# Reordering the convolution-branch output mixer, latent, value and query/key preparation, and overlapping the mixer's last steps with the start of attention

A Trainium2 kernel in Tile, reviewed for correctness before it was run.

## The reference

~~~python
import jax, jax.numpy as jnp
from jax import lax
import numpy as np
D_MODEL = 1024
BATCH = 1
SEQ = 1024
DEPTH = 1
CHUNK = 64
Q_BLOCK = 128
CONV_DIM = D_MODEL // 2
CONV_WIDTH = 3
N_HEADS = 8
NOPE_DIM = 64
ROPE_DIM = 32
V_DIM = 64
Q_LORA = 384
KV_LORA = 256
ROPE_THETA = 10000.0
D_FF = 2816
PLE_DIM = 256
EPS = 1e-6
QK_DIM = NOPE_DIM + ROPE_DIM
SPLIT_SIZES = (CONV_DIM, CONV_DIM, CONV_DIM, Q_LORA, KV_LORA, ROPE_DIM, D_MODEL, D_MODEL)
N_IN = CONV_DIM * 3 + Q_LORA + KV_LORA + ROPE_DIM + 2 * D_MODEL
kernel_name = "hybrid_conv_mla_gated_stream_block"
def _rmsnorm(x, g):
    xf = x.astype(jnp.float32)
    y = xf * lax.rsqrt(jnp.mean(xf * xf, axis=-1, keepdims=True) + EPS)
    return (y * g.astype(jnp.float32)).astype(x.dtype)
def _causal_dwconv3(x, w):
    s = x.shape[1]
    xp = jnp.pad(x, ((0, 0), (CONV_WIDTH - 1, 0), (0, 0)))
    return xp[:, 0:s] * w[0] + xp[:, 1:s + 1] * w[1] + xp[:, 2:s + 2] * w[2]
def _rope(x, positions):
    half = ROPE_DIM // 2
    inv = 1.0 / (ROPE_THETA ** (jnp.arange(half, dtype=jnp.float32) * (2.0 / ROPE_DIM)))
    ang = positions.astype(jnp.float32)[..., None] * inv
    cos = jnp.cos(ang)[:, :, None, :]
    sin = jnp.sin(ang)[:, :, None, :]
    xf = x.astype(jnp.float32)
    x1, x2 = xf[..., :half], xf[..., half:]
    return jnp.concatenate([x1 * cos - x2 * sin, x2 * cos + x1 * sin], axis=-1).astype(x.dtype)
def _chunk_causal_attention(q, k, v):
    bsz, s, h, dqk = q.shape
    nblk = s // Q_BLOCK
    scale = dqk ** -0.5
    k_chunk = jnp.arange(s) // CHUNK
    qb = q.reshape(bsz, nblk, Q_BLOCK, h, dqk).transpose(1, 0, 2, 3, 4)
    kf = k.astype(jnp.float32)
    vf = v.astype(jnp.float32)
    neg = jnp.finfo(jnp.float32).min
    def one_block(args):
        qi, bi = args
        q_chunk = (bi * Q_BLOCK + jnp.arange(Q_BLOCK)) // CHUNK
        mask = k_chunk[None, :] <= q_chunk[:, None]
        sc = jnp.einsum('bqhd,bkhd->bhqk', qi.astype(jnp.float32), kf) * scale
        sc = jnp.where(mask[None, None], sc, neg)
        pr = jax.nn.softmax(sc, axis=-1)
        return jnp.einsum('bhqk,bkhd->bqhd', pr, vf)
    out = lax.map(one_block, (qb, jnp.arange(nblk)))
    return out.transpose(1, 0, 2, 3, 4).reshape(bsz, s, h, v.shape[-1]).astype(v.dtype)
def setup_inputs(seed: int = 0) -> dict:
    key = jax.random.key(seed)
    ks = jax.random.split(key, 32)
    L = DEPTH
    f32 = jnp.float32
    def w(k, shape, fan_in):
        return jax.random.normal(k, shape, f32) * (fan_in ** -0.5)
    def gain(k, shape):
        return 1.0 + 0.05 * jax.random.normal(k, shape, f32)
    x = jax.random.normal(ks[0], (BATCH, SEQ, D_MODEL), f32)
    p = jax.random.normal(ks[1], (DEPTH, BATCH, SEQ, PLE_DIM), f32)
    offset = jax.random.randint(ks[2], (BATCH, 1), 0, 4096, dtype=jnp.int32)
    positions = offset + jnp.arange(SEQ, dtype=jnp.int32)[None, :]
    return {
        "x": x,
        "p": p,
        "positions": positions,
        "g_mix_pre": gain(ks[3], (L, D_MODEL)),
        "w_in": w(ks[4], (L, D_MODEL, N_IN), D_MODEL),
        "conv_a_w": w(ks[5], (L, CONV_WIDTH, CONV_DIM), CONV_WIDTH),
        "w_a_out": w(ks[6], (L, CONV_DIM, D_MODEL), CONV_DIM),
        "g_q_lat": gain(ks[7], (L, Q_LORA)),
        "w_q_up": w(ks[8], (L, Q_LORA, N_HEADS * QK_DIM), Q_LORA),
        "g_kv_lat": gain(ks[9], (L, KV_LORA)),
        "w_kv_up": w(ks[10], (L, KV_LORA, N_HEADS * (NOPE_DIM + V_DIM)), KV_LORA),
        "w_b_out": w(ks[11], (L, N_HEADS * V_DIM, D_MODEL), N_HEADS * V_DIM),
        "w_o": w(ks[12], (L, D_MODEL, D_MODEL), D_MODEL),
        "g_mix_post": gain(ks[13], (L, D_MODEL)),
        "g_ffn_pre": gain(ks[14], (L, D_MODEL)),
        "w_ffn_up": w(ks[15], (L, D_MODEL, 2 * D_FF), D_MODEL),
        "conv_ffn_w": w(ks[16], (L, CONV_WIDTH, 2 * D_FF), CONV_WIDTH),
        "b_ffn_conv": 0.01 * jax.random.normal(ks[17], (L, 2 * D_FF), f32),
        "w_ffn_down": w(ks[18], (L, D_FF, D_MODEL), D_FF),
        "g_ffn_post": gain(ks[19], (L, D_MODEL)),
        "w_ple_proj": w(ks[20], (L, PLE_DIM, D_MODEL), PLE_DIM),
        "w_ple_gate": w(ks[21], (L, D_MODEL, D_MODEL), D_MODEL),
        "g_ple_post": gain(ks[22], (L, D_MODEL)),
    }
def reference(x, p, positions, g_mix_pre, w_in, conv_a_w, w_a_out, g_q_lat, w_q_up,
              g_kv_lat, w_kv_up, w_b_out, w_o, g_mix_post, g_ffn_pre, w_ffn_up,
              conv_ffn_w, b_ffn_conv, w_ffn_down, g_ffn_post, w_ple_proj, w_ple_gate,
              g_ple_post):
    bsz, s, _ = x.shape
    split_pts = list(np.cumsum(SPLIT_SIZES)[:-1])
    h = x
    for i in range(DEPTH):
        u = _rmsnorm(h, g_mix_pre[i])
        z = u @ w_in[i]
        a_b, a_c, a_x, q_lat, kv_lat, k_rope, gate_a, gate_b = jnp.split(z, split_pts, axis=-1)
        ya = a_b * _causal_dwconv3(a_c * a_x, conv_a_w[i])
        ya = ya @ w_a_out[i]
        q = (_rmsnorm(q_lat, g_q_lat[i]) @ w_q_up[i]).reshape(bsz, s, N_HEADS, QK_DIM)
        kv = (_rmsnorm(kv_lat, g_kv_lat[i]) @ w_kv_up[i]).reshape(bsz, s, N_HEADS, NOPE_DIM + V_DIM)
        q_nope, q_pe = q[..., :NOPE_DIM], q[..., NOPE_DIM:]
        k_nope, v = kv[..., :NOPE_DIM], kv[..., NOPE_DIM:]
        q_pe = _rope(q_pe, positions)
        k_pe = _rope(k_rope[:, :, None, :], positions)
        q_full = jnp.concatenate([q_nope, q_pe], axis=-1)
        k_full = jnp.concatenate(
            [k_nope, jnp.broadcast_to(k_pe, (bsz, s, N_HEADS, ROPE_DIM))], axis=-1)
        ob = _chunk_causal_attention(q_full, k_full, v).reshape(bsz, s, N_HEADS * V_DIM)
        yb = ob @ w_b_out[i]
        mixed = jax.nn.sigmoid(gate_a) * ya + jax.nn.sigmoid(gate_b) * yb
        h = h + _rmsnorm(mixed @ w_o[i], g_mix_post[i])
        u2 = _rmsnorm(h, g_ffn_pre[i])
        up = _causal_dwconv3(u2 @ w_ffn_up[i], conv_ffn_w[i]) + b_ffn_conv[i]
        f_gate, f_val = up[..., :D_FF], up[..., D_FF:]
        f = (jax.nn.gelu(f_gate, approximate=True) * f_val) @ w_ffn_down[i]
        h = h + _rmsnorm(f, g_ffn_post[i])
        e = p[i] @ w_ple_proj[i]
        g = jax.nn.sigmoid(h @ w_ple_gate[i])
        h = h + _rmsnorm(e * g, g_ple_post[i])
    return h
_drawn_inputs = setup_inputs
def setup_inputs(seed=0):
    import zlib
    import numpy as np
    out = dict(_drawn_inputs(seed))
    spreads = {}
    factors = {'g_q_lat': 8.0, 'g_kv_lat': 8.0, 'b_ffn_conv': 7.772}
    for name, (base, spread) in spreads.items():
        noise = np.random.default_rng([zlib.crc32(name.encode()), seed]).standard_normal(out[name].shape)
        drawn = base * np.exp(spread * noise) if base else spread * noise
        out[name] = __import__('jax').numpy.asarray(drawn.astype(out[name].dtype))
    for name, factor in factors.items():
        out[name] = (out[name] * factor).astype(out[name].dtype)
    return out
~~~

## The kernel before

This version passed the check below.

~~~python
import math
from contextlib import ExitStack
import concourse.bass as bass
import concourse.tile as tile
from concourse import bass_utils, mybir
from concourse._compat import with_exitstack
from concourse.masks import make_identity
F32 = mybir.dt.float32
F32R = mybir.dt.float32r
I32 = mybir.dt.int32
AF = mybir.ActivationFunctionType
ALU = mybir.AluOpType
AX = mybir.AxisListType
P = 128
S = 1024
HALF = 512
D = 1024
NH = 8
EPS = 1e-6
SCALE = 96 ** -0.5
NEG = -3.0e38
MAGIC = 12582912.0
NFF = 22
NSLOT = 51
QUADS = (9, 13, 17, 21, 25, 29, 34, 38)
NBLK = 7
INV_2PI_BITS = 0x28BE60DB9391054A
def _turn_parts(n):
    parts = []
    v = INV_2PI_BITS
    top = 62
    for i in range(n):
        lo = top - 12 * (i + 1)
        parts.append(float((v >> lo) & 0xFFF) * 2.0 ** (lo - 64))
    return parts
COL = {}
_n = 0
for _name, _cnt in (
    ("g_mix_pre", 8), ("g_q_lat", 3), ("g_kv_lat", 2), ("g_mix_post", 8), ("g_ffn_pre", 8),
    ("g_ffn_post", 8), ("g_ple_post", 8), ("conv_a", 12), ("conv_f", 132), ("b_f", 44),
    ("inv", 1), ("sign", 1),
):
    COL[_name] = _n
    _n += _cnt
NVEC = _n
class Ring:
    def __init__(self, items):
        self.items = list(items)
        self.n = 0
    def __call__(self):
        self.n += 1
        return self.items[(self.n - 1) % len(self.items)]
    def become(self, items):
        k = self.n % len(self.items)
        old = self.items[k:] + self.items[:k]
        self.items = [i for i in items if i not in old] + [i for i in old if i in items]
        self.n = 0
@with_exitstack
def kernel_body(
    ctx: ExitStack,
    tc: tile.TileContext,
    x: bass.AP,
    p: bass.AP,
    pos: bass.AP,
    vec: bass.AP,
    w_ple: bass.AP,
    w_in: bass.AP,
    w_aout: bass.AP,
    w_q: bass.AP,
    w_k: bass.AP,
    w_v: bass.AP,
    w_bout: bass.AP,
    w_o: bass.AP,
    w_up: bass.AP,
    w_down: bass.AP,
    w_gate: bass.AP,
    out: bass.AP,
):
    nc = tc.nc
    V, G, A = nc.vector, nc.gpsimd, nc.scalar
    cpool = ctx.enter_context(tc.tile_pool(name="const", bufs=1))
    apool = ctx.enter_context(tc.tile_pool(name="slots", bufs=1, reuse_waits="tile"))
    tiny = ctx.enter_context(tc.tile_pool(name="tiny", bufs=4))
    pspool = ctx.enter_context(tc.tile_pool(name="ps", bufs=1, space=bass.MemoryType.PSUM))
    dram = ctx.enter_context(tc.tile_pool(name="dram", bufs=1, space=bass.MemoryType.DRAM))
    psum = pspool.tile([P, 8 * HALF], F32, name="psum")
    held = [(None, None)] * NSLOT
    quad_of = {b + j: (b, j) for b in QUADS for j in range(4)}
    def slot(i, dt):
        b, j = quad_of.get(i, (i, None))
        if held[b][0] != dt:
            n = S if j is None else 4 * S
            held[b] = (dt, apool.tile([P, n], dt, tag=f"s{b}", name=f"s{b}"))
        t = held[b][1]
        return t if j is None else t[:, j * S : (j + 1) * S]
    def several(slots, dt, h):
        b, j = quad_of[slots[0]]
        slot(slots[0], dt)
        v = held[b][1].rearrange("p (k h n) -> p k h n", k=4, h=2)
        return v[:, j : j + len(slots), h, :]
    def f32(i):
        return slot(i, F32)
    def f32r(i):
        return slot(i, F32R)
    def hs(h):
        return slice(h * HALF, (h + 1) * HALF)
    def single(i, h):
        return f32(i)[:, hs(h)]
    def singles(*slots):
        return [(i, h) for i in slots for h in range(2)]
    def parts(i):
        return f32r(i)[:, hs(0)], f32r(i)[:, hs(1)]
    def f(ap):
        return ap.bitcast(F32)
    def bank(i, n=1):
        return psum[:, i * HALF : (i + n) * HALF]
    vecs = cpool.tile([P, NVEC], F32, name="vecs")
    ones = cpool.tile([P, P], F32, name="ones")
    ident = cpool.tile([P, P], F32, name="ident")
    V.memset(ones, 1.0)
    make_identity(nc, ident)
    def col(name, i=0):
        c = COL[name] + i
        return vecs[:, c : c + 1]
    d_e = dram.tile([8, P, S], F32, name="d_e")
    d_l = dram.tile([6, P, S], F32, name="d_l")
    d_yp = dram.tile([4, P, S], F32, name="d_yp")
    d_ya = dram.tile([8, P, S], F32, name="d_ya")
    d_sg = dram.tile([16, P, S], F32, name="d_sg")
    d_h1 = dram.tile([8, P, S], F32, name="d_h1")
    d_z = dram.tile([NFF, P, S], F32, name="d_z")
    d_f = dram.tile([NFF, P, S], F32, name="d_f")
    d_v = dram.tile([NH, P, 8, P], F32, name="d_v")
    d_trig = dram.tile([2, P, P], F32, name="d_trig")
    wblk = Ring(range(NBLK))
    last = []
    def split(src, hi, lo, eng=None):
        A.copy(hi, src)
        last.append((eng or V).tensor_sub(lo, src, f(hi)))
        return last[-1]
    def block(src, eng=None, dst=None):
        n = src.shape[1]
        hi, lo = parts(wblk() if dst is None else dst)
        split(src, hi[:, :n], lo[:, :n], eng or G)
        return hi, lo
    def wide(src, eng, at=(None, None)):
        hi, lo = (f32r(wblk() if i is None else i) for i in at)
        split(src, hi, lo, eng)
        return [(hi[:, hs(i)], lo[:, hs(i)]) for i in range(2)]
    def load_w(src, raws, cols=1024, dst=(None, None), eng=None):
        raw = f32(raws())
        nc.sync.dma_start(raw[:, :cols], src)
        return [block(raw[:, c : min(c + HALF, cols)], eng, d) for c, d in zip(range(0, cols, HALF), dst)]
    def load_all(w, raws, others):
        where = [None] * NBLK + list(others)
        return [load_w(w[c], raws, dst=where[2 * c : 2 * c + 2]) for c in range(8)]
    def wide_all(w, raws, others):
        where, ws = [None] * NBLK + list(others), []
        for c in range(8):
            raw = f32(raws())
            nc.sync.dma_start(raw, w[c])
            ws.append(wide(raw, V, where[2 * c : 2 * c + 2]))
        return ws
    def linear(out_ps, w, wc, X, half, cs=None, start=True, stop=True):
        n = len(X)
        cs = cs or slice(0, HALF)
        for a, (pw, px) in enumerate(((0, 0), (1, 0), (0, 1))):
            for k in range(n):
                c = wc + k * P
                nc.tensor.matmul(
                    out_ps,
                    w[c // HALF][pw][:, c % HALF : c % HALF + P],
                    X[k][half][px][:, cs],
                    start=start and a == 0 and k == 0,
                    stop=stop and a == 2 and k == n - 1,
                )
    def rstd(acc, dim, sb, rb, n=HALF):
        nb = n // P
        sums, R = bank(sb)[:, :nb], bank(rb)[:, :n]
        for j in range(nb):
            nc.tensor.matmul(
                sums[:, j : j + 1], acc[:, j * P : (j + 1) * P], ones[:, 0:1], start=True, stop=True
            )
        v, t, r = (tiny.tile([P, 4], F32, tag=f"rs_{x}", name=f"rs_{x}")[:, :nb] for x in "vtr")
        V.tensor_scalar(v, sums, 1.0 / dim, EPS, op0=ALU.mult, op1=ALU.add)
        A.activation(t, v, AF.Sqrt)
        V.reciprocal(r, t)
        V.tensor_mul(t, r, r)
        V.tensor_mul(t, t, v)
        V.tensor_scalar(t, t, -0.5, 1.5, op0=ALU.mult, op1=ALU.add)
        V.tensor_mul(r, r, t)
        for j in range(nb):
            nc.tensor.transpose(R[:, j * P : (j + 1) * P], r[:, j : j + 1].to_broadcast([P, P]), ident)
        return R
    def square_sum(acc, src, accs, sqs):
        n = src.shape[1]
        at = (accs if acc is None else sqs)()
        sq = (single(*at) if isinstance(at, tuple) else bank(at))[:, :n]
        A.activation(sq, src, AF.Square)
        if acc is None:
            return sq
        V.tensor_add(acc, acc, sq)
        return acc
    def x_blocks(u, slots):
        names = ("B11", "B21", "B22", "T2", "T3", "T1", "T4")
        where = {n: slots[4 * i : 4 * i + 4] for i, n in enumerate(names)}
        B, ends = {}, {}
        def operand(name, k0, h, n=2):
            B[name] = [parts(i) for i in where[name]]
            if where[name][0] not in quad_of:
                n = 1
            for i in range(0, 4, n):
                if n == 1:
                    ends[name] = split(single(u[k0 + i], h), *B[name][i], V)
                else:
                    to, of = where[name][i : i + n], u[k0 + i : k0 + i + n]
                    ends[name] = split(several(of, F32, h), several(to, F32R, 0), several(to, F32R, 1), V)
        def first():
            operand("B11", 0, 0)
            operand("B21", 4, 0)
        def sub(dst, a, b):
            d, a_, b_ = (several(u[k : k + 4], F32, h) for k, h in (dst, a, b))
            return V.tensor_sub(d, a_, b_)
        def second():
            b11, b12, b21, b22 = (0, 0), (0, 1), (4, 0), (4, 1)
            operand("B22", 4, 1)
            sub(b11, b12, b11)
            sub(b12, b22, b12)
            sub(b22, b22, b11)
            operand("T2", 4, 1)
            ends["sum"] = sub(b21, b21, b22)
        def third(w=None):
            with ExitStack() as after:
                for i in (ends["sum"], ends["T2"], *([w["end"]] if w else [])):
                    after.enter_context(tc.issue_after(i.ins))
                operand("T3", 0, 1)
                operand("T1", 0, 0)
                operand("T4", 4, 0)
            return ends["T4"].ins
        return B, first, second, third
    def prod(pt, w, blk):
        for a, (pw, px) in enumerate(((0, 0), (1, 0), (0, 1))):
            for k in range(4):
                nc.tensor.matmul(
                    pt, w[pw][:, k * P : (k + 1) * P], blk[k][px],
                    start=a == 0 and k == 0, stop=a == 2 and k == 3,
                )
    def first_row(src, B, raws, banks, d11, m1, add=False):
        raw = f32(raws())
        nc.sync.dma_start(raw, src)
        w = wide(raw, V)
        b1, b2 = bank(banks()), bank(banks())
        prod(b1, w[0], B["B11"])
        A.copy(m1, b1)
        prod(b2, w[1], B["B21"])
        if add:
            V.tensor_add(d11, d11, b2)
        else:
            A.copy(d11, b2)
    def weights(src0, src1, raws, early=False, who=(V, G, G, G)):
        r0, r1 = f32(raws()), f32(raws())
        nc.sync.dma_start(r1, src1)
        nc.sync.dma_start(r0, src0)
        a11, a12, a21, a22 = r0[:, hs(0)], r0[:, hs(1)], r1[:, hs(0)], r1[:, hs(1)]
        w = {}
        if not early:
            w["A11"], w["A12"] = wide(r0, who[0])
        w["A22"] = block(a22, who[1])
        who[2].tensor_add(a22, a21, a22)
        w["S3 made"] = who[3].tensor_sub(a21, a11, a21)
        V.tensor_sub(a11, a22, a11)
        V.tensor_sub(a12, a12, a11)
        w["S2"], w["S4"] = wide(r0, V)
        w["S3"], w["S1"] = wide(r1, V)
        w["end"] = last[-1]
        return w
    def pair(w, B, banks, out0, out1, hooks=(), add=None):
        d11, d12, d21, d22 = out0[:, hs(0)], out0[:, hs(1)], out1[:, hs(0)], out1[:, hs(1)]
        half = add == "half"
        add = None if half else add
        def times(a, b):
            pt = bank(banks())
            prod(pt, w[a], B[b])
            return pt
        m1, u3 = (d12, d22 if half else d21) if add is None else add
        u2 = m1
        if "A11" in w:
            A.copy(m1, times("A11", "B11"))
            V.tensor_add(d11, times("A12", "B21"), m1)
        else:
            with tc.issue_after(w["S3 made"].ins):
                G.tensor_add(d11, d11, m1)
        V.tensor_add(u2, times("S2", "T2"), m1)
        V.tensor_add(u3, times("S3", "T3"), u2)
        if half:
            G.tensor_add(d21, d21, u3)
        if add is not None:
            for d, u_ in ((d22, u3), (d21, u3), (d12, u2)):
                G.tensor_add(d, d, u_)
        pt = times("S1", "T1")
        for hook in hooks[:1]:
            hook()
        V.tensor_add(d22, u3 if add is None else d22, pt)
        V.tensor_add(d12, d12, pt)
        V.tensor_add(d21, d21, times("A22", "T4"))
        pt = times("S4", "B22")
        for hook in hooks[1:]:
            hook()
        V.tensor_add(d12, d12, pt)
    raws = Ring([7, 8, 42, 43])
    mm = Ring(range(6))
    SS, RB = 6, 7
    u = [*range(38, 42), *range(34, 38)]
    ps, rw = [f32(raws()) for _ in range(2)], [f32(raws()) for _ in range(2)]
    pX = [[None, None] for _ in range(2)]
    wple = [[None, None] for _ in range(2)]
    def load_p(h):
        for k in range(2):
            nc.sync.dma_start(ps[k][:, hs(h)], p[k * P : (k + 1) * P, hs(h)])
    def load_wple(c, i):
        nc.sync.dma_start(rw[c][:, hs(i)], w_ple[c][:, hs(i)])
    def load_x(h, ks):
        for k in ks:
            nc.sync.dma_start(single(u[k], h), x[k * P : (k + 1) * P, hs(h)])
    def split_p(h):
        for k in range(2):
            pX[k][h] = parts(21 + 2 * h + k)
            split(ps[k][:, hs(h)], *pX[k][h], V)
    load_p(0)
    load_wple(0, 0)
    A.dma_start(vecs, vec)
    load_x(0, range(4))
    load_wple(0, 1)
    load_x(0, range(4, 8))
    load_p(1)
    for i in range(2):
        load_wple(1, i)
    load_x(1, range(8))
    split_p(0)
    for i in range(2):
        wple[0][i] = block(rw[0][:, hs(i)], V if i == 0 else G)
    split_p(1)
    for i in range(2):
        wple[1][i] = block(rw[1][:, hs(i)], G)
    sqs, accs = Ring(singles(44)), Ring(singles(45))
    es = Ring(range(29, 33))
    B, first, second, third = x_blocks(u, [*range(9, 33), *range(38, 42)])
    for h in range(2):
        acc = None
        for k in range(8):
            acc = square_sum(acc, single(u[k], h), accs, sqs)
        R = rstd(acc, D, SS, RB)
        for k in range(8):
            t = single(u[k], h)
            V.scalar_tensor_tensor(t, t, col("g_mix_pre", k), R, op0=ALU.mult, op1=ALU.mult)
        if h == 0:
            first()
        e_ = [f32(es()) for _ in range(4)]
        for hh in range(2):
            for i in range(4):
                pt = bank(mm())
                linear(pt, wple[h], i * 2 * P, pX, hh)
                A.copy(e_[i][:, hs(hh)], pt)
        for i in range(4):
            A.dma_start(d_e[4 * h + i], e_[i])
    wblk.become([*range(NBLK), 33, 50])
    def gate_weights(i, early=False, who=(V, G, G, G)):
        return weights(w_in[17 + 2 * i], w_in[18 + 2 * i], raws, early, who)
    def gate_pair(i, o, o2, early=False, hooks=(), w=None):
        pair(w or gate_weights(i, early), B, mm, f32(o), f32(o2), hooks)
        for j, o_ in enumerate((o, o2)):
            for h in range(2):
                A.activation(single(o_, h), single(o_, h), AF.Sigmoid)
            A.dma_start(d_sg[2 * i + j], f32(o_))
    early, spilled = [47, 48, 45, 49], (0, 1, 6, 7)
    for n, i in enumerate([*spilled, *range(2, 6)]):
        o = f32(early[n % 4])
        first_row(w_in[17 + 2 * i], B, raws, mm, o[:, hs(0)], o[:, hs(1)])
        if i in spilled:
            nc.sync.dma_start(d_z[i], o)
    second()
    w = gate_weights(2, True, (V, V, V, V))
    behind = third(w)
    others = Ring([44, 46])
    def spilled_pair(i, o, hooks=()):
        nc.sync.dma_start(f32(o), d_z[i])
        gate_pair(i, o, others(), True, hooks)
    for n, i in enumerate(range(2, 6)):
        if n:
            with tc.issue_after(behind):
                w = gate_weights(i, True, (V, V, V, V) if n == 1 else (V, G, G, G))
        gate_pair(i, early[n], others(), True, w=w)
    for i in range(2):
        spilled_pair(i, early[i])
    def rotary_tables():
        tb = iter(range(11))
        def tt():
            i = next(tb)
            return f32(36 + i // 8)[:, (i % 8) * P : (i % 8 + 1) * P]
        posi = tt().bitcast(I32)
        A.dma_start(posi, pos)
        ang, ahr, al, r1, big, small, y, sn, cs = (tt() for _ in range(9))
        V.tensor_copy(ang, posi)
        V.tensor_scalar_mul(ang, ang, col("inv"))
        ah = tiny.tile([P, P], F32R, name="ah", bufs=1)
        V.tensor_copy(ah, ang)
        V.tensor_copy(ahr, f(ah))
        V.tensor_sub(al, ang, ahr)
        c = _turn_parts(5)
        def frac_of(dst, a, part):
            V.tensor_scalar(r1, a, part, MAGIC, op0=ALU.mult, op1=ALU.add)
            V.tensor_scalar(r1, r1, MAGIC, None, op0=ALU.subtract)
            V.scalar_tensor_tensor(dst, a, part, r1, op0=ALU.mult, op1=ALU.subtract)
        def frac(t_):
            V.tensor_scalar(r1, t_, MAGIC, MAGIC, op0=ALU.add, op1=ALU.subtract)
            V.tensor_sub(t_, t_, r1)
        frac_of(big, ahr, c[0])
        frac(big)
        for a, part in ((ahr, c[1]), (al, c[0])):
            frac_of(y, a, part)
            V.tensor_add(big, big, y)
        frac(big)
        frac_of(small, ahr, c[2])
        frac_of(y, al, c[1])
        V.tensor_add(small, small, y)
        for a, part in ((al, c[2]), (ahr, c[3]), (al, c[3]), (ahr, c[4])):
            V.scalar_tensor_tensor(small, a, part, small, op0=ALU.mult, op1=ALU.add)
        V.tensor_add(big, big, small)
        frac(big)
        V.tensor_scalar(y, big, -1.0, None, op0=ALU.mult)
        V.tensor_max(y, y, big)
        V.tensor_scalar(y, y, -1.0, 0.25, op0=ALU.mult, op1=ALU.add)
        V.tensor_scalar(big, big, 0.49999997, -0.49999997, op0=ALU.min, op1=ALU.max)
        A.activation(sn, big, AF.Sin, scale=2.0 * math.pi)
        A.activation(cs, y, AF.Sin, scale=2.0 * math.pi)
        A.dma_start(d_trig[0], cs)
        A.dma_start(d_trig[1], sn)
    def conv3(dst, src, ws, bias=None):
        w0, w1, w2 = ws
        if bias is None:
            A.activation(dst, src, AF.Copy, scale=w2)
        else:
            A.activation(dst, src, AF.Identity, bias=bias, scale=w2)
        for i, w in ((1, w1), (2, w0)):
            V.scalar_tensor_tensor(dst[:, i:], src[:, : S - i], w, dst[:, i:], op0=ALU.mult, op1=ALU.add)
    for g in range(2):
        ys = [34, 35]
        v, e = f32(47), f32(48)
        for j in range(2):
            ct = 2 * g + j
            pair(weights(w_in[4 + ct], w_in[8 + ct], raws), B, mm, v, e)
            V.tensor_mul(v, v, e)
            conv3(f32(ys[j]), v, [col("conv_a", ct * 3 + i) for i in range(3)])
        if g == 0:
            rotary_tables()
        pair(weights(w_in[2 * g], w_in[2 * g + 1], raws), B, mm, v, e)
        for j, z in ((1, e), (0, v)):
            V.tensor_mul(f32(ys[j]), f32(ys[j]), z)
            A.dma_start(d_yp[2 * g + j], f32(ys[j]))
    outs = Ring([47, 48, 34])
    Rs = {}
    for grp, dim, pairs in (("kv", 256, ((3, 4),)), ("q", 384, ((0, 1), (2, 5)))):
        acc = [None, None]
        for k0, k1 in pairs:
            o = outs(), outs()
            w1 = w_in[12 + k1] if k1 < 5 else w_in[33]
            pair(weights(w_in[12 + k0], w1, raws), B, mm, f32(o[0]), f32(o[1]))
            for k, o_ in zip((k0, k1), o):
                A.dma_start(d_l[k], f32(o_))
                if k < 5:
                    for h in range(2):
                        acc[h] = square_sum(acc[h], single(o_, h), accs, sqs)
        for h in range(2):
            R = rstd(acc[h], dim, SS, RB)
            Rs[grp, h] = single(35 if grp == "kv" else 36, h)
            A.copy(Rs[grp, h], R)
    outs = Ring([47, 48, 34, 44])
    yX = [[None, None] for _ in range(4)]
    w_ao = []
    def mixer_in():
        for k, i in enumerate(range(9, 13)):
            nc.sync.dma_start(f32(i), d_yp[k])
        for k, i in enumerate(range(9, 13)):
            for h in range(2):
                yX[k][h] = parts((25 if h == 0 else 29) + k)
                split(single(i, h), *yX[k][h], V if h else G)
    def mixer_load():
        w_ao.append(load_w(w_aout[len(w_ao)], raws))
    others = outs
    for i in (6, 7):
        spilled_pair(i, outs(), (mixer_in, mixer_load) if i == 7 else ())
    raws = Ring([7, 8])
    wblk.become(range(NBLK))
    lraw = Ring([46, 45, 47])
    lops = Ring([*range(9, 17), 48, 49])
    sas = Ring([40, 41])
    vss = Ring([17, 18])
    lX = [[None, None] for _ in range(5)]
    T = [f32(34), f32(37)]
    qfs, wqs = Ring(singles(45)), Ring([47, 44])
    Qs = Ring([19, 20, 17, 18])
    KE = [[21], [22]]
    KO = [[23, 46], [24]]
    def mixer_out(ft, h):
        pt = bank(mm())
        linear(pt, w_ao[ft // 2], (ft % 2) * 4 * P, yX, h)
        V.tensor_mul(sa[-1][:, hs(h)], sa[-1][:, hs(h)], pt)
        if h:
            A.dma_start(d_ya[ft], sa[-1])
    def latent(k, grp, g, i):
        l = f32(lraw())
        nc.sync.dma_start(l, d_l[k])
        for h in range(2):
            t = l[:, hs(h)]
            V.scalar_tensor_tensor(t, t, col(g, i), Rs[grp, h], op0=ALU.mult, op1=ALU.mult)
            lX[k][h] = parts(lops())
            split(t, *lX[k][h], G)
    def rotary_key():
        trig, kr = f32(38), f32(39)
        for g in range(8):
            src = d_trig[g // 2 % 2].rearrange("(b f) c -> f b c", f=16)
            nc.sync.dma_start(trig[g * 16 : (g + 1) * 16, :].rearrange("f (b c) -> f b c", b=8), src)
        nc.sync.dma_start(kr, d_l[5])
        V.tensor_scalar_mul(trig, trig, col("sign"))
        V.tensor_mul(kr, kr, trig)
        for odd, t in enumerate(T):
            a, z = (0, 64) if odd else (64, 0)
            V.tensor_scalar_mul(t[a : a + 64], trig[a : a + 64], SCALE)
            G.memset(t[z : z + 64], SCALE)
        for a in range(0, P, 64):
            A.copy(trig[a : a + 32], kr[a + 32 : a + 64])
            A.copy(trig[a + 32 : a + 64], kr[a : a + 32])
        G.tensor_add(kr, kr, trig)
        for slots, a in ((KE, 64), (KO, 0)):
            for h in range(2):
                for i in slots[h]:
                    hi, lo = parts(i)
                    split(kr[a : a + 64, hs(h)], hi[a : a + 64], lo[a : a + 64])
    def value(tt_):
        pt = bank(mm())
        h, o = tt_ // 4, (tt_ % 4) * P
        n = 0
        for part, pw in ((0, 0), (0, 1), (1, 0)):
            for k in range(2):
                nc.tensor.matmul(
                    pt, lX[3 + k][h][part][:, o : o + P], wv[k][pw], start=n == 0, stop=n == 5,
                )
                n += 1
        vs = f32r(vss()).rearrange("p (a b d) -> p a b d", b=2, d=P)
        src = pt.rearrange("p (a b d) -> p a b d", b=2, d=64)
        for i, (hi_, lo_) in enumerate(((0, 64), (64, 0))):
            split(src[:, :, i, :], vs[:, :, i, hi_ : hi_ + 64], vs[:, :, i, lo_ : lo_ + 64])
        nc.sync.dma_start(
            d_v[:, :, tt_, :].rearrange("h p d -> p h d"), f(vs.rearrange("p a b d -> p (a b) d"))
        )
    wq = {}
    def query_load(hd):
        if hd < NH:
            raw = single(7, hd % 2)[:, :384]
            nc.sync.dma_start(raw, w_q[hd])
            wq[hd] = [block(raw, None, wqs())]
    def query(hd, h, banks):
        if hd == NH:
            return
        pt = bank(banks())
        linear(pt, wq[hd], 0, lX[0:3], h)
        t = single(*qfs())
        V.tensor_mul(t, pt, T[hd % 2][:, hs(h)])
        q = Qs()
        split(t, *parts(q), G)
        Q[hd, h] = q
    def key(pr, h, banks):
        if pr == NH // 2:
            return
        pt = bank(banks())
        linear(pt, wk, pr * 2 * P, lX[3:5], h)
        for odd, slots in enumerate((KE[h], KO[h])):
            i = slots[pr % len(slots)]
            a = 64 * odd
            hi, lo = parts(i)
            split(pt[a : a + 64], hi[a : a + 64], lo[a : a + 64])
            K[2 * pr + odd, h] = i
    Q, K = {}, {}
    for k in (3, 4):
        latent(k, "kv", "g_kv_lat", k - 3)
    wv = load_w(w_v, raws, dst=(44, 45))
    sa = []
    extra = {
        2: lambda: [latent(k, "q", "g_q_lat", k) for k in range(3)],
        4: rotary_key,
        13: lambda: key(0, 0, mm),
        14: lambda: [query(0, h, mm) for h in range(2)],
    }
    extra.update({5 + t: (lambda t=t: value(t)) for t in range(8)})
    for n in range(16):
        if n % 4 == 0 and n < 12:
            mixer_load()
        if n % 2 == 0:
            sa.append(f32(sas()))
            nc.sync.dma_start(sa[-1], d_sg[n // 2])
        mixer_out(n // 2, n % 2)
        if n == 3:
            wk = load_w(w_k, raws, dst=(50, 33))
        if n == 11:
            query_load(0)
        if n in extra:
            extra[n]()
    oX = [[None, None] for _ in range(4)]
    mX = [[None, None] for _ in range(8)]
    oslots = range(25, 33)
    zt = [parts(42), parts(43)]
    vts = Ring([0, 1])
    prr = Ring([5, 8, 38, 39, 40, 41])
    tts = Ring([4, 2, 3, 6])
    ops = Ring(singles(35) + [(36, 0)])
    obs = Ring([f32(36)[:, HALF + i * 256 : HALF + (i + 1) * 256] for i in range(2)])
    sbk, tpb, pob = Ring(range(4)), Ring([4, 5, 6]), Ring([7])
    for pair_ in zt:
        for t in pair_:
            G.memset(f(t[:, 256:384]), 0.0)
    def scores(hd, b):
        prs = []
        for i in (2 * b, 2 * b + 1):
            n = P * (i + 1)
            if n > HALF and sbk.n % 2:
                sbk()
            st_ = bank(sbk(), 2 if n > HALF else 1)
            if n > HALF:
                sbk()
            h, o = i // 4, (i % 4) * P
            q = parts(Q[hd, h])
            for part_q, part_k in ((0, 0), (0, 1), (1, 0)):
                for kh in range((n + HALF - 1) // HALF):
                    lo_ = kh * HALF
                    w_ = max(min(n - lo_, HALF), 256)
                    nc.tensor.matmul(
                        st_[:, lo_ : lo_ + w_],
                        q[part_q][:, o : o + P],
                        parts(K[hd, kh])[part_k][:, 0:w_],
                        start=part_q == 0 and part_k == 0,
                        stop=part_q == 1,
                    )
            V.memset(st_[0:64, n - 64 : n], NEG)
            nm, sm, ri = (tiny.tile([P, 1], F32, tag=x_, name=x_) for x_ in ("nm", "sm", "ri"))
            V.reduce_max(nm, st_[:, 0:n], axis=AX.X, negate=True)
            pr = f32(prr())
            A.activation(pr[:, 0:n], st_[:, 0:n], AF.Exp, bias=nm, accum_out=sm)
            V.reciprocal(ri, sm)
            (V if n <= 256 else G).tensor_scalar(pr[:, 0:n], pr[:, 0:n], ri, 1.0, op0=ALU.mult, op1=ALU.mult)
            prs.append(pr)
        return prs
    def weighted(hd, b, prs, vt, o):
        po = bank(pob())
        def times_v(kp, th, tl):
            for kk in range(2):
                kt = 2 * kp + kk
                for t_, part in ((th, 0), (tl, 1)):
                    nc.tensor.matmul(
                        po[:, 0:256], vt[:, kt, :], t_[:, kk * 256 : (kk + 1) * 256],
                        start=kt == 0 and part == 0, stop=kt == 2 * b + 1 and part == 1,
                    )
        for kp in range(b + 1):
            pt = bank(tpb())
            for kk in range(2):
                kt = 2 * kp + kk
                for qi in range(2):
                    c0 = (kk * 2 + qi) * P
                    if kt <= 2 * b + qi:
                        nc.tensor.transpose(pt[:, c0 : c0 + P], prs[qi][:, kt * P : (kt + 1) * P], ident)
            if kp == b:
                th, tl = zt[b % 2]
                split(pt[:, 0:256], th[:, 0:256], tl[:, 0:256])
                split(pt[:, 384:512], th[:, 384:512], tl[:, 384:512])
            else:
                th, tl = parts(tts())
                split(pt, th, tl)
            if kp:
                times_v(kp - 1, *z)
            z = th, tl
        times_v(b, *z)
        oh = obs()
        a, z = (64, 0) if hd % 2 else (0, 64)
        A.copy(oh[a : a + 64], po[z : z + 64, 0:256])
        V.tensor_add(o[b // 2][a : a + 64, (b % 2) * 256 : (b % 2 + 1) * 256], po[a : a + 64, 0:256], oh[a : a + 64])
    steps = [(hd, b) for hd in range(NH) for b in range(4)]
    nxt = scores(0, 0)
    for n, (hd, b) in enumerate(steps):
        if b == 0:
            query_load(hd + 1)
            vt = f32r(vts()).rearrange("p (t d) -> p t d", d=P)
            nc.sync.dma_start(f(vt), d_v[hd])
            if hd % 2 == 0:
                key(hd // 2, 1, tpb)
                opair = [single(*ops()) for h in range(2)]
        prs, nxt = nxt, scores(*steps[n + 1]) if n + 1 < len(steps) else None
        if b == 1 and hd % 2:
            key((hd + 1) // 2, 0, tpb)
        if b in (1, 2):
            query(hd + 1, b - 1, tpb)
        weighted(hd, b, prs, vt, opair)
        if b == 3 and hd % 2:
            for h in range(2):
                oX[hd // 2][h] = parts(oslots[hd - 1 + h])
                split(opair[h], *oX[hd // 2][h])
    mm = Ring(range(4))
    mg = Ring(range(42, 51))
    for ft in range(8):
        if ft % 2 == 0:
            w = load_w(w_bout[ft // 2], raws)
        ya, sb = f32(mg()), f32(mg())
        nc.sync.dma_start(ya, d_ya[ft])
        nc.sync.dma_start(sb, d_sg[8 + ft])
        for h in range(2):
            ya_, sb_ = ya[:, hs(h)], sb[:, hs(h)]
            pt = bank(mm())
            linear(pt, w, (ft % 2) * 4 * P, oX, h)
            V.tensor_mul(sb_, sb_, pt)
            V.tensor_add(ya_, ya_, sb_)
            mX[ft][h] = parts(9 + 8 * h + ft)
            split(ya_, *mX[ft][h])
    u = [*range(38, 42), *range(34, 38)]
    wos = load_all(w_o, raws, range(25, 34))
    sqs, accs, accs2 = Ring([5, 6]), Ring(singles(47)), Ring(singles(49))
    xrs = Ring(singles(42, 43))
    sbk, rbk = Ring([4]), Ring([7])
    B, first, second, third = x_blocks(u, [*range(9, 33), *range(38, 42)])
    for h in range(2):
        acc = None
        for ft in range(8):
            pt = bank(mm())
            linear(pt, wos[ft], 0, mX, h)
            A.copy(single(u[ft], h), pt)
            acc = square_sum(acc, pt, accs, sqs)
        R = rstd(acc, D, sbk(), rbk())
        acc = None
        for k in range(8):
            xr = single(*xrs())
            nc.sync.dma_start(xr, x[k * P : (k + 1) * P, hs(h)])
            y = single(u[k], h)
            V.scalar_tensor_tensor(y, y, col("g_mix_post", k), R, op0=ALU.mult, op1=ALU.mult)
            G.tensor_add(y, y, xr)
            nc.sync.dma_start(d_h1[k, :, hs(h)], y)
            acc = square_sum(acc, y, accs2, sqs)
        R = rstd(acc, D, sbk(), rbk())
        for k in range(8):
            y = single(u[k], h)
            V.scalar_tensor_tensor(y, y, col("g_ffn_pre", k), R, op0=ALU.mult, op1=ALU.mult)
        if h == 0:
            first()
        else:
            second()
    wblk.become([*range(NBLK), 45, 50])
    free = [48, 49, 34, 35, 36, 37]
    tps = Ring([4, 6])
    order = [*range(16, NFF), *range(16)]
    rows = [order[n] for n in (1, 3, 5, 7, 8, 10, 11, 13, 14, 16, 18, 20)]
    early = dict(zip(rows[:4], (44, 33, 46, 47)))
    spilled = rows[4:]
    for n, j in enumerate([*spilled, *early]):
        z0 = f32([*early.values()][n % 4])
        first_row(w_up[j], B, raws, mm, z0[:, hs(0)], z0[:, hs(1)])
        if j in spilled:
            nc.sync.dma_start(d_z[j], z0)
    raws = Ring([42, 43, 7, 8])
    mm = Ring(range(4))
    def up_weights(j):
        return weights(w_up[j], w_up[NFF + j], raws, j in rows, (V, V, V, V) if j in order[:2] else (G, G, G, G))
    w = up_weights(order[0])
    behind = third(w)
    def up(j, w):
        z0 = early[j] if j in early else free.pop(0)
        if j in spilled:
            nc.sync.dma_start(f32(z0), d_z[j])
        z1 = free.pop(0)
        pair(w, B, mm, f32(z0), f32(z1))
        return j, z0, z1
    def gated(j, z0, z1, fo=None):
        cv = []
        for z, ti in ((z0, j), (z1, NFF + j)):
            t = bank(tps(), 2)
            conv3(t, f32(z), [col("conv_f", ti * 3 + i) for i in range(3)], col("b_f", ti))
            cv.append(t)
        fo = fo or free.pop(0)
        A.activation(f32(fo), cv[0], AF.Gelu_apprx_tanh)
        V.tensor_mul(f32(fo), f32(fo), cv[1])
        nc.sync.dma_start(d_f[j], f32(fo))
        free.extend([z0, z1, fo])
    before = up(order[0], w)
    for j in order[1:]:
        with tc.issue_after(behind):
            w = up_weights(j)
        now = up(j, w)
        gated(*before)
        before = now
    extra = [i for i in free if i not in quad_of][:2]
    free = [i for i in free if i not in extra]
    yacc = [*free[:6], *before[1:]]
    extra = [42, 43, *extra]
    def tail_tiles(h, slots, fraw, after=None):
        fX = [[None, None] for _ in range(6)]
        for k in range(6):
            raw = single(*fraw())
            nc.sync.dma_start(raw, d_f[16 + k, :, hs(h)])
            fX[k][h] = parts(slots[k])
            with tc.issue_after(after) if after else ExitStack():
                split(raw, *fX[k][h], V)
        return fX
    def down(fX, h, o, w16, w20):
        pt = bank(mm())
        linear(pt, w16, (o % 2) * HALF, fX[:4], h, stop=False)
        linear(pt, w20, (o % 4) * 256, fX[4:], h, start=False)
        y = single(yacc[o], h)
        if h:
            V.tensor_add(y, y, pt)
        else:
            A.copy(y, pt)
    def tail_weights(c):
        raw = f32(raws())
        nc.sync.dma_start(raw, w_down[c])
        return wide(raw, V)
    def down_tail(fX, h, hooks={}):
        for o in range(8):
            if o % 4 == 0:
                w20 = tail_weights(20 + o // 4)
            if o % 2 == 0:
                w16 = tail_weights(16 + o // 2)
            down(fX, h, o, w16, w20)
            hooks.get(o, lambda: None)()
    plans = (
        (range(29, 33), range(38, 42), [9, 17, 13, 25, 21, 0, 29]),
        (range(38, 42), range(9, 13), [17, 21, 25, 0, 29, 13, 38]),
    )
    def blocks_of(g):
        u = [*plans[g][0], *plans[g][1]]
        for k in range(8):
            nc.sync.dma_start(f32(u[k]), d_f[8 * g + k])
        starts = plans[g][2]
        return x_blocks(u, [i for a in starts for i in (range(a, a + 4) if a else extra)])
    fX = tail_tiles(0, [*range(21, 25), *extra[2:]], Ring(singles(*yacc[2:5])))
    B, first, second, third = blocks_of(0)
    first()
    down_tail(fX, 0, {3: lambda: gated(*before, fo=before[2])})
    splits = last[-1]
    wblk.become(range(NBLK))
    m1s = [single(*i) for i in singles(45, 50)]
    u3s = singles(12)
    mm = Ring(range(6))
    ends = {}
    for g in range(2):
        if g:
            B, first, second, third = blocks_of(1)
            first()
        raws = Ring([7, 8] if g else [7, 8, 45, 50])
        for i in range(4):
            d11 = single(yacc[2 * i], 0)
            first_row(w_down[8 * g + 2 * i], B, raws, mm, d11, m1s[i] if g else single(yacc[2 * i], 1), True)
        def down_weights(i):
            return weights(w_down[8 * g + 2 * i], w_down[8 * g + 2 * i + 1], raws, True, (V, V, V, V))
        w = down_weights(0)
        with ExitStack() if g else tc.issue_after(splits.ins):
            second()
        third(w if g == 0 else None)
        raws = Ring([10, 11, 7, 8] if g else [45, 50, 7, 8])
        for i in range(4):
            if i:
                w = down_weights(i)
            ends[i] = w["end"].ins
            pair(
                w, B, mm, f32(yacc[2 * i]), f32(yacc[2 * i + 1]),
                add=(m1s[i], single(*u3s[i % 2])) if g else "half",
            )
    fX = tail_tiles(1, [*range(17, 23)], Ring(singles(9)), ends[3])
    hrs = Ring(singles(12, 9))
    sqs, accs = Ring([6, 7]), Ring(singles(50))
    hX = [[None, None] for _ in range(8)]
    h_ends = {}
    hslots = [*range(29, 33), *range(13, 17)], range(17, 25)
    SS, RB = 6, 7
    def second_residual(h):
        acc = None
        for k in range(8):
            acc = square_sum(acc, single(yacc[k], h), accs, sqs)
        R = rstd(acc, D, SS, RB)
        for k in range(8):
            hr = single(*hrs())
            nc.sync.dma_start(hr, d_h1[k, :, hs(h)])
            y = single(yacc[k], h)
            V.scalar_tensor_tensor(y, y, col("g_ffn_post", k), R, op0=ALU.mult, op1=ALU.mult)
            (G if k % 2 else V).tensor_add(hr, hr, y)
            hX[k][h] = parts(hslots[h][k])
            end = split(hr, *hX[k][h], V if k % 2 else G)
            if k == 6:
                h_ends[h] = end.ins
    second_residual(0)
    down_tail(fX, 1)
    second_residual(1)
    mm, sqs = Ring(range(4)), Ring([4, 5])
    sbk, rbk = Ring([6]), Ring([7])
    ers, ors = Ring(singles(10, 11)), Ring(singles(42, 12, 9, 7, 8))
    wgs = wide_all(w_gate, raws, [*range(25, 29), 43, *range(38, 42)])
    for h, o, n in ((0, 0, 512), (1, 0, 256), (1, 256, 256)):
        acc = None
        cs = slice(o, o + n)
        base = h * HALF + o
        for ft in range(8):
            er = single(*ers())[:, :n]
            nc.sync.dma_start(er, d_e[ft, :, base : base + n])
            pt = bank(mm())[:, :n]
            linear(pt, wgs[ft], 0, hX, h, cs)
            g_ = single(yacc[ft], h)[:, cs]
            A.activation(g_, pt, AF.Sigmoid)
            V.tensor_mul(g_, g_, er)
            acc = square_sum(acc, g_, accs, sqs)
        R = rstd(acc, D, sbk(), rbk(), n)
        for k in range(8):
            o_ = single(*ors())[:, :n]
            g_ = single(yacc[k], h)[:, cs]
            hi, lo = hX[k][h]
            with tc.issue_after(h_ends[h]):
                G.tensor_add(o_, f(hi[:, cs]), f(lo[:, cs]))
            V.scalar_tensor_tensor(g_, g_, col("g_ple_post", k), R, op0=ALU.mult, op1=ALU.mult)
            (G if k in (0, 2, 4) else V).tensor_add(o_, o_, g_)
            (nc.sync if k % 2 else A).dma_start(out[k * P : (k + 1) * P, base : base + n], o_)
_INV_FREQ_BITS = [
    0x3F800000, 0x3F0FF59A, 0x3EA1E89B, 0x3E361887, 0x3DCCCCCD, 0x3D6655C2, 0x3D0186E3, 0x3C91AD39,
    0x3C23D70A, 0x3BB8449C, 0x3B4F3E38, 0x3AE91528, 0x3A83126F, 0x3A136A16, 0x39A5CB60, 0x393A7753,
]
def _layout(inputs):
    import numpy as np
    a = {k: np.asarray(v) for k, v in inputs.items()}
    def blocks(w, per):
        K, Fo = w.shape
        t = w.reshape(K // P, P, Fo // P // per, per, P).transpose(2, 1, 3, 0, 4)
        return np.ascontiguousarray(t).reshape(Fo // P // per, P, per * K)
    def cols(v):
        return v.reshape(-1, P).T
    def cols3(w):
        return w.reshape(3, -1, P).transpose(2, 1, 0).reshape(P, -1)
    def swapped(w):
        return np.concatenate([w, w[..., 16:], w[..., :16]], axis=-1)
    w_in = a["w_in"][0]
    w_q = a["w_q_up"][0].reshape(384, 8, 96)
    nope, rot = w_q[:, :, :64], swapped(w_q[:, :, 64:])
    w_q = np.concatenate(
        [np.concatenate([(nope, rot), (rot, nope)][i % 2], axis=2)[:, i] for i in range(8)], axis=1
    )
    w_kv = a["w_kv_up"][0].reshape(256, 8, 128)
    down = a["w_ffn_down"][0]
    w_kr = np.tile(swapped(w_in[:, 2176:2208]), 2)
    inv = np.array(_INV_FREQ_BITS, np.uint32).view(np.float32)
    sign = np.array([1.0] * 32 + [-1.0] * 16 + [1.0] * 16, np.float32)
    vec = np.concatenate(
        [
            cols(a["g_mix_pre"][0]), cols(a["g_q_lat"][0]), cols(a["g_kv_lat"][0]), cols(a["g_mix_post"][0]),
            cols(a["g_ffn_pre"][0]), cols(a["g_ffn_post"][0]), cols(a["g_ple_post"][0]),
            cols3(a["conv_a_w"][0]), cols3(a["conv_ffn_w"][0]), cols(a["b_ffn_conv"][0]),
            np.tile(inv, 8)[:, None], np.tile(sign, 2)[:, None],
        ],
        axis=1,
    )
    return {
        "x": a["x"][0].T,
        "p": a["p"][0, 0].T,
        "pos": np.repeat(a["positions"].reshape(8, P), 16, axis=0),
        "vec": vec,
        "w_ple": blocks(a["w_ple_proj"][0], 4),
        "w_in": np.concatenate([blocks(w_in[:, :2176], 1), blocks(w_in[:, 2208:], 1), blocks(w_kr, 1)], axis=0),
        "w_aout": blocks(a["w_a_out"][0], 2),
        "w_q": blocks(w_q, 1),
        "w_k": blocks(w_kv[:, :, :64].reshape(256, 512), 4)[0],
        "w_v": w_kv[:, :, 64:].reshape(2, P, 512).transpose(1, 0, 2).reshape(P, 1024),
        "w_bout": blocks(a["w_b_out"][0], 2),
        "w_o": blocks(a["w_o"][0], 1),
        "w_up": blocks(a["w_ffn_up"][0], 1),
        "w_down": np.concatenate(
            [blocks(down[:1024], 1), blocks(down[1024:2048], 1), blocks(down[2048:2560], 2), blocks(down[2560:], 4)],
            axis=0,
        ),
        "w_gate": blocks(a["w_ple_gate"][0], 1),
    }
_INS = [
    "x", "p", "pos", "vec", "w_ple", "w_in", "w_aout", "w_q", "w_k", "w_v", "w_bout", "w_o",
    "w_up", "w_down", "w_gate",
]
_OUTS = [((1024, 1024), "float32")]
def kernel(**inputs):
    import numpy as _np
    import concourse.bacc as _bacc
    import concourse.tile as _tile
    from concourse import mybir as _mybir
    from concourse.bass_utils import run_bass_kernel_spmd as _run
    inputs = _layout(inputs)
    nc = _bacc.Bacc("TRN2", target_bir_lowering=False, num_devices=1)
    arrays, args = {}, []
    for name in _INS:
        a = _np.ascontiguousarray(inputs[name])
        arrays[f"in_{name}_dram"] = a
        args.append(nc.dram_tensor(f"in_{name}_dram", a.shape, _mybir.dt.from_np(a.dtype), kind="ExternalInput").ap())
    for i, (shape, dtype) in enumerate(_OUTS):
        dt = _mybir.dt.from_np(_np.dtype(dtype))
        args.append(nc.dram_tensor(f"out_{i}_dram", shape, dt, kind="ExternalOutput").ap())
    with _tile.TileContext(nc, schedule_with_timeline_sim=True) as tc:
        kernel_body(tc, *args)
    r = _run(nc, [arrays], core_ids=[0])
    got = r.results[0]["out_0_dram"]
    return _np.ascontiguousarray(got.T).reshape(1, 1024, 1024)
~~~

## The change

The convolution branch's output projection is gated and spilled in sixteen half-tile steps, interleaved with preparing latents, values, queries and keys for attention. The change starts values, the first query and the first key earlier, and prefetches each gate tile one feature tile ahead through a ring of three slots. The last three mixer steps move into the start of attention, so the tensor engine has work while the first softmax runs. Staging slots and the last weight block's destination are chosen so that these longer lifetimes fit, and the rotary key's low-part subtraction moves to GpSimd.

~~~diff
--- before.py
+++ after.py
@@ -484,17 +484,17 @@
             for h in range(2):
                 yX[k][h] = parts((25 if h == 0 else 29) + k)
                 split(single(i, h), *yX[k][h], V if h else G)
     def mixer_load():
-        w_ao.append(load_w(w_aout[len(w_ao)], raws))
+        w_ao.append(load_w(w_aout[len(w_ao)], raws, dst=(6, 3) if len(w_ao) == 3 else (None, None)))
     others = outs
     for i in (6, 7):
         spilled_pair(i, outs(), (mixer_in, mixer_load) if i == 7 else ())
     raws = Ring([7, 8])
     wblk.become(range(NBLK))
-    lraw = Ring([46, 45, 47])
+    lraw = Ring([46, 45, 47, 46, 47])
     lops = Ring([*range(9, 17), 48, 49])
-    sas = Ring([40, 41])
+    sas = Ring([40, 41, 43])
     vss = Ring([17, 18])
     lX = [[None, None] for _ in range(5)]
     T = [f32(34), f32(37)]
     qfs, wqs = Ring(singles(45)), Ring([47, 44])
@@ -503,11 +503,11 @@
     KO = [[23, 46], [24]]
     def mixer_out(ft, h):
         pt = bank(mm())
         linear(pt, w_ao[ft // 2], (ft % 2) * 4 * P, yX, h)
-        V.tensor_mul(sa[-1][:, hs(h)], sa[-1][:, hs(h)], pt)
+        V.tensor_mul(sa[ft][:, hs(h)], sa[ft][:, hs(h)], pt)
         if h:
-            A.dma_start(d_ya[ft], sa[-1])
+            A.dma_start(d_ya[ft], sa[ft])
     def latent(k, grp, g, i):
         l = f32(lraw())
         nc.sync.dma_start(l, d_l[k])
         for h in range(2):
@@ -534,9 +534,9 @@
         for slots, a in ((KE, 64), (KO, 0)):
             for h in range(2):
                 for i in slots[h]:
                     hi, lo = parts(i)
-                    split(kr[a : a + 64, hs(h)], hi[a : a + 64], lo[a : a + 64])
+                    split(kr[a : a + 64, hs(h)], hi[a : a + 64], lo[a : a + 64], G)
     def value(tt_):
         pt = bank(mm())
         h, o = tt_ // 4, (tt_ % 4) * P
         n = 0
@@ -586,26 +586,33 @@
     wv = load_w(w_v, raws, dst=(44, 45))
     sa = []
     extra = {
         2: lambda: [latent(k, "q", "g_q_lat", k) for k in range(3)],
-        4: rotary_key,
-        13: lambda: key(0, 0, mm),
-        14: lambda: [query(0, h, mm) for h in range(2)],
+        11: lambda: [query(0, h, mm) for h in range(2)],
+        12: lambda: key(0, 0, mm),
     }
-    extra.update({5 + t: (lambda t=t: value(t)) for t in range(8)})
-    for n in range(16):
+    extra.update({3 + t: (lambda t=t: value(t)) for t in range(2, 8)})
+    extra[3] = lambda: value(0)
+    extra[4] = lambda: [value(1), rotary_key()]
+    def mixer_gate(ft):
+        sa.append(f32(sas()))
+        nc.sync.dma_start(sa[-1], d_sg[ft])
+    def mixer_step(n):
         if n % 4 == 0 and n < 12:
             mixer_load()
-        if n % 2 == 0:
-            sa.append(f32(sas()))
-            nc.sync.dma_start(sa[-1], d_sg[n // 2])
+        if n % 2 == 0 and n < 14:
+            mixer_gate(n // 2 + 1)
         mixer_out(n // 2, n % 2)
         if n == 3:
-            wk = load_w(w_k, raws, dst=(50, 33))
-        if n == 11:
+            wk.extend(load_w(w_k, raws, dst=(50, 33)))
+        if n == 8:
             query_load(0)
         if n in extra:
             extra[n]()
+    wk = []
+    mixer_gate(0)
+    for n in range(13):
+        mixer_step(n)
     oX = [[None, None] for _ in range(4)]
     mX = [[None, None] for _ in range(8)]
     oslots = range(25, 33)
     zt = [parts(42), parts(43)]
@@ -682,9 +689,12 @@
         a, z = (64, 0) if hd % 2 else (0, 64)
         A.copy(oh[a : a + 64], po[z : z + 64, 0:256])
         V.tensor_add(o[b // 2][a : a + 64, (b % 2) * 256 : (b % 2 + 1) * 256], po[a : a + 64, 0:256], oh[a : a + 64])
     steps = [(hd, b) for hd in range(NH) for b in range(4)]
+    mm = Ring(range(4, 7))
+    mixer_step(13)
     nxt = scores(0, 0)
+    mixer_step(14)
     for n, (hd, b) in enumerate(steps):
         if b == 0:
             query_load(hd + 1)
             vt = f32r(vts()).rearrange("p (t d) -> p t d", d=P)
@@ -692,8 +702,10 @@
             if hd % 2 == 0:
                 key(hd // 2, 1, tpb)
                 opair = [single(*ops()) for h in range(2)]
         prs, nxt = nxt, scores(*steps[n + 1]) if n + 1 < len(steps) else None
+        if n == 0:
+            mixer_step(15)
         if b == 1 and hd % 2:
             key((hd + 1) // 2, 0, tpb)
         if b in (1, 2):
             query(hd + 1, b - 1, tpb)
~~~

## The check

The check is the build for the chip, then a run in the instruction-level simulator with its race detector on. The run must end, and the outputs must be finite and agree with the reference within bounds. The ways it can end:

A. it passes
B. a data race: two accesses to the same memory (SBUF, PSUM or DRAM) that nothing orders, a PSUM bank conflict among them
C. a semaphore race: a wait that different increments can meet, or an increment or clear that is not ordered with a wait and can change what the wait sees
D. deadlock or hang: instructions wait on each other for ever, whether the build finds the cycle, the simulator stops, or the run times out
E. NaN or inf turns up in an output or on the way
F. wrong values: finite, but they differ from the reference by more than the check allows
G. a read of memory that was never written or still holds another tile's data, or an access out of bounds
H. the build refuses the kernel: no space, an operand or instruction that the hardware rules do not allow, or a check of the builder such as low-precision accumulation
I. the chip stops the program with an error

## The review, before the run

**Last mixer weights (least trusted).** `dst=(6, 3) if len(w_ao) == 3` bypasses the `wblk` ring, so a clash with `w_ao[2]`, still live at n = 8..11, would give silent wrong values. Counting `wblk` calls settles it.
- `wple` takes 4, so the nine-slot ring becomes [33,50,4,5,6,0,1,2,3].
- Eight `first_row` calls take 16. Six early gate weights take 30. Six full convolution pairs take 42. Three latent pairs take 21. Gates 6 and 7 take 10. The total is 119.
- The hook's `w_ao[0]` takes positions 119 and 120, which are slots 4 and 5.
- `become(range(NBLK))` then leaves [6,0,1,2,3,4,5]. `w_ao[1]` gets 6,0 and `w_ao[2]` gets 1,2.
- At n = 8, slot 6 is past its last read (n = 5) and slot 3 is unused. `w_ao[3]` is safe there.

**Life of `w_ao[3]` in attention.** It is read until `mixer_step(15)`, traced in trip 0. `vts` takes slot 0 and `prr` takes 5 and 8. `tts` ([4,2,3,6]) is first called in `weighted(0, 1)`, in trip 1; `weighted(0, 0)` uses only `zt`. All uses of 3 and 6 are F32R, so they share one tile and overlap tracking orders the write after the read.

**Gate ring.** `sas` gives ft 0..7 the slots 40,41,43,40,41,43,40,41. Gate ft+1 is loaded at n = 2·ft, so its slot's previous owner is ft−2, already stored.
- Slot 43 last holds `sa[5]`, finished at n = 11. `zt = [parts(42), parts(43)]` changes its dtype, hence its tile, after n = 12. No later access names the old tile.
- `sa[6]` and `sa[7]` sit in 40 and 41. Scores (0,0) use 5,8 and (0,1) use 38,39. Scores (0,2) reach 40,41 in trip 1, after `mixer_step(15)` in trip 0. Quad 38 remains F32 throughout, so no tile is lost.
- `sa[ft]` always exists: index 0 is made before the loop and index 7 at n = 12.

**Slots 45, 46, 47.** `lraw` yields 46,45 for kv and 47,46,47 for q, so q latents no longer touch slot 45, which holds `wv[1]`. `value(7)` runs at n = 10 and the first `qfs` use of 45 is at n = 11. Slot 47 becomes the query weight at n = 8, after the n = 2 latents. Slot 46 becomes KO at n = 4, after the latents.

**Order of producers.** `rotary_key` (n = 4) fills T before `query` at n = 11. The query weight arrives at n = 8. `wk` is extended at n = 3 and read at n = 12. `value` covers t = 0..7 at n = 3..10. Steps 0..12, then 13, 14 and 15 each run once. The closures see the current `mm`, and `extra` is still the dictionary.

**PSUM.** Steps 13, 14 and 15 take banks 4, 5 and 6 from `mm = Ring(range(4, 7))`, shared with `tpb`. `sbk` uses 0..3 and `pob` uses 7. All are slices of one `psum` tile, so same-bank accesses are ordered. Each `linear` opens and closes its own group.

**Engine move.** `split(kr[...], ..., G)` reads `kr`, which is SBUF. The Trainium skill's "PSUM — Partial Sum Buffer" bars GpSimd from PSUM operands, and that bar does not apply here. G already writes F32R low parts in `block`.

**Later ring phase.** `wblk` now stands at 4 instead of 6 before `w_bout`. The o-projection's seven undirected blocks get 4,5,6,0,1,2,3, still distinct. No later code names slots 0..6 directly (the 0 in `plans` is a marker for `extra`), so the rest is a relabelling.

**Deadlock.** Each new tile's old accessors (43, 45, 46, 47, 5) precede it in the trace and do not depend on it.

**Numerics.** Operands, products and precision splits are the same as before.

A 0.91, B 0.02, C 0.01, D 0.02, E 0.005, F 0.02, G 0.01, H 0.004, I 0.001

Forecast: A

## The result

The version passed the check. It also gave the right result on a Trainium2 chip.

## Which parts matter

Each of these was run through the same check:

- the change without its part at lines 488 to 488 (from `w_ao.append(load_w(w_aout[len(w_ao)], raws))`) of the kernel before: passed the check
- the change without its part at lines 507 to 538 (from `V.tensor_mul(sa[-1][:, hs(h)], sa[-1][:, hs(h)], pt)`) of the kernel before: gave wrong values ("output 0 (1, 1024, 1024): relative error 7.023e-02 (under 2e-2 is asked for); farthest at (0, 984, 856): 0.6611487865447998 for 1.568842887878418")

## Why

**Gate index.** `mixer_gate(0)` runs before the loop, and at every even n below 14 `mixer_gate(n // 2 + 1)` appends one tile more before `mixer_out(n // 2, n % 2)`. For ft below 7 the newest tile in `sa` is therefore gate ft+1, and the product must name `sa[ft]`.

The run without the part at lines 507 to 538 shows the slip. It keeps `sa[-1]`, and gave wrong values, relative error 7.023e-02. By count, `d_ya[0]` to `d_ya[6]` then hold gate ft+1 times output tile ft. At ft = 7 `sa[-1]` is still `sa[7]`, already multiplied in steps 12 and 13, so tile 7 is multiplied twice. All eight tiles are wrong, yet every access is ordered, so no race is reported.

In the kernel before, `sa[-1]` was right because each gate was appended only when its own tile began. The left-out part also puts the rotary key's low-part subtraction back on V. The kernel before did that on V and passed, so that edit does not explain the error.

**Gate slots.** `sas = Ring([40, 41, 43])` gives `sa[5]` slot 43 and `sa[6]`, `sa[7]` slots 40 and 41. `sa[5]` is finished at n = 11, before `zt` takes slot 43 as F32R. Slots 40 and 41 go to probabilities only with scores (0, 2), traced in trip 1, after `mixer_step(15)` in trip 0. Both uses are F32 in one tile, so the later write waits for the store. Another slot order was not run.

**Last mixer weights.** `dst=(6, 3)` is not needed for the right result: the change without it passed. By the ring count `w_ao[3]` then takes slots 3 and 4. Slot 4 last held the first block of `w_ao[0]`, read until n = 1. The first `tts()` call takes slot 4 in `weighted(0, 1)`, in trip 1, after step 15. With (6, 3) those slots come third and fourth in `tts`, so reuse comes later. That this helps speed is an inference; no timing is shown.

**Raw staging.** At n = 8 the `w_ao[3]` load takes slot 7, by count of `raws` from `w_v` on. `query_load(0)` in the same step then loads the first half of slot 7. Both use the same F32 tile, so the second DMA waits for the splits that read the first.

**Value weights.** With `Ring([46, 45, 47, 46, 47])` the query latents use 47, 46, 47, while `wv[1]` stays in slot 45. With the old three-slot ring, the last query latent took slot 45 as a new tile after `wv` was placed there. The kernel before passed like that, which fits Tile holding the new tile until the old one's readers are done. The old ring inside this version was not run.

**Order of the attention inputs.** Queries at n = 11 follow the q latents (n = 2), `rotary_key` (n = 4) and `query_load(0)` (n = 8). `key(0, 0, mm)` at n = 12 follows `wk.extend` at n = 3. A plain `wk = load_w(...)` inside `mixer_step` would make a local name and leave `key` with an empty list (not run).

**PSUM.** Steps 13, 14 and 15 take banks 4, 5 and 6, outside the score banks 0..3 and bank 7. All are slices of one `psum` tile, and each `linear` opens and closes its own group. Keeping `Ring(range(6))` there was not run.

**Not settled.** The third gate slot, the new latent ring, the bank ring, and the move to G were not removed one by one.

## On a chip

The version also gave the right result on a Trainium2 chip, so a simulator pass is not the only evidence. How many chip runs were made is not shown. The Trainium skill's "PSUM — Partial Sum Buffer" says reads near the edge of a collision can return wrong data without the error being raised, so one good result does not cover every timing.

## The review in hindsight

The forecast was right. The steps that decided it were the ring counts for `wblk` and `sas`, together with placing `mixer_step(15)` before scores (0, 2) and `weighted(0, 1)` in code order.

The review gave least trust to `dst=(6, 3)` and rightly cleared it by count: a placement by hand can clash with a live block. The run without that part also passed, which shows that the argument is not needed; it does not show that the check of it was wasted. The review's count put the ring at [6,0,1,2,3,4,5], so the plain ring would have given slots 3 and 4, which the same trace clears. It never asked what the ring would give without the argument.

The place where a left-out part changed the output was the gate index. The review closed it with "`sa[ft]` always exists", which proves there is no index error but not that the right gate meets the right tile. The count was at hand: gate ft+1 is appended before `mixer_out(ft, 0)`, so `sa[-1]` would have been one ahead.

It also did not mention that `query_load(0)` and `w_ao[3]` stage through slot 7 in the same step. That is safe, but it was left unchecked.

## What to carry to other kernels

When a load is moved one iteration ahead, look for every use that means "the newest one", such as `[-1]`, and check that it now names the item by its own index. Such a slip can leave every access ordered and give finite wrong values, as the run with `sa[-1]` kept did. When a change places a buffer by hand, also work out what the ring would have given, since the placement may not be what keeps the result right.
